# A change to a kernel

A Trainium2 kernel in raw Bass for eight cores. Each change is traced through the code before it is run; then its result is given, and at the end why.

## The inputs

From the reference program:

~~~python
D_MODEL = 1024
BATCH = 4
SEQ = 8192
DEPTH = 1
N_META = 16
GLA_HEADS = 4
GLA_DK = D_MODEL // 2
GLA_DV = D_MODEL
GLA_DKH = GLA_DK // GLA_HEADS
GLA_DVH = GLA_DV // GLA_HEADS
GLA_RANK = 16
GATE_TAU = 16.0
CHUNK = 64
META_PAD = CHUNK - N_META
CONF_CH = D_MODEL
CONF_K = 31
D_FF = 2816
FFN_K = 3
IN_WIDTHS = (GLA_DK, GLA_DK, GLA_DV, GLA_DV, GLA_RANK, 2 * CONF_CH, D_MODEL, D_MODEL)
N_IN = sum(IN_WIDTHS)
RMS_EPS = 1e-6
LN_EPS = 1e-5
def setup_inputs(seed: int = 0) -> dict:
    key = jax.random.key(seed)
    ks = jax.random.split(key, 24)
    nrm = lambda k, shape, s: jax.random.normal(k, shape, jnp.float32) * s
    return {
        "x": nrm(ks[0], (BATCH, SEQ, D_MODEL), 1.0),
        "meta_tokens": nrm(ks[1], (N_META, D_MODEL), 1.0),
        "norm_mix_g": 1.0 + nrm(ks[2], (DEPTH, D_MODEL), 0.02),
        "w_in": nrm(ks[3], (DEPTH, D_MODEL, N_IN), D_MODEL ** -0.5),
        "w_alpha_up": nrm(ks[4], (DEPTH, GLA_RANK, GLA_DK), GLA_RANK ** -0.5),
        "b_alpha": nrm(ks[5], (DEPTH, GLA_DK), 0.1),
        "gla_norm_g": 1.0 + nrm(ks[6], (DEPTH, GLA_DV), 0.02),
        "w_gla_o": nrm(ks[7], (DEPTH, GLA_DV, D_MODEL), GLA_DV ** -0.5),
        "conf_dw_w": nrm(ks[8], (DEPTH, CONF_K, CONF_CH), CONF_K ** -0.5),
        "conf_dw_b": nrm(ks[9], (DEPTH, CONF_CH), 0.02),
        "conf_ln_g": 1.0 + nrm(ks[10], (DEPTH, CONF_CH), 0.02),
        "conf_ln_b": nrm(ks[11], (DEPTH, CONF_CH), 0.02),
        "w_conf_o": nrm(ks[12], (DEPTH, CONF_CH, D_MODEL), CONF_CH ** -0.5),
        "w_out": nrm(ks[13], (DEPTH, D_MODEL, D_MODEL), D_MODEL ** -0.5),
        "norm_ffn_g": 1.0 + nrm(ks[14], (DEPTH, D_MODEL), 0.02),
        "w_up": nrm(ks[15], (DEPTH, D_MODEL, 2 * D_FF), D_MODEL ** -0.5),
        "ffn_dw_w": nrm(ks[16], (DEPTH, FFN_K, D_FF), FFN_K ** -0.5),
        "ffn_dw_b": nrm(ks[17], (DEPTH, D_FF), 0.02),
        "w_down": nrm(ks[18], (DEPTH, D_FF, D_MODEL), D_FF ** -0.5),
        "final_norm_g": 1.0 + nrm(ks[19], (D_MODEL,), 0.02),
    }
~~~

## The kernel

This version passes the check below. Parts that the changes do not touch are left out, as marked.

~~~python
import numpy as np
from contextlib import ExitStack
import concourse.bass as bass
import concourse.mybir as mybir
from concourse.bass_utils import run_bass_kernel_spmd
F32 = mybir.dt.float32
BF16 = mybir.dt.bfloat16
AF = mybir.ActivationFunctionType
ALU = mybir.AluOpType
D = 1024
NB = 3
TTM = NB * 128
DFF = 2816
NFC = DFF // 128
CK = 31
HALO = CK - 1
N_IN = 7184
RMS_EPS = 1e-6
LN_EPS = 1e-5
NSLOT = 5
NPE_TAPS = 29
NPSUM = 8
PB = 4
PT = PB * 128
R_FG, R_G1, R_GG, R_CB, R_LG, R_LB, R_G2, R_CW, R_BA, R_FF = 0, 1, 2, 3, 4, 5, 6, 7, 38, 39
NROW = 64
class Bank:
    def __init__(self, b, n):
        self.b = b
        self.n = n
class Banks:
    def __init__(self):
        self.nxt = 0
        self.held = set()
        self.count = [0] * NPSUM
        self.at = {}
    def take(self, *name, hold=False):
        while self.nxt in self.held:
            self.nxt = (self.nxt + 1) % NPSUM
        b = self.nxt
        self.nxt = (b + 1) % NPSUM
        if hold:
            self.held.add(b)
        u = Bank(b, self.count[b])
        self.count[b] += 1
        self.at[name] = u
        return u
    def free(self, u):
        self.held.discard(u.b)
def build_program(npre_blocks, nfull_blocks):
    nc = bass.Bass("TRN2", target_bir_lowering=False)
    dt = lambda name, shape, dtype, kind: nc.dram_tensor(name, shape, dtype, kind=kind).ap()
# ... lines 53 to 73 left out
    def ws_piece(W, c0, ncols=256):
        return (W[:, c0:c0 + ncols].rearrange("(k p) j -> p k j", p=128), 8, ncols)
    def as_piece(W, k0, nk, c0):
        return (W[k0 * 128:(k0 + nk) * 128, c0:c0 + 512].rearrange("(k p) j -> p k j", p=128), nk, 512)
    def add(name, spec):
        pid[name] = len(pieces)
        pieces.append(spec)
# ... lines 81 to 111 left out
    NP = len(pieces)
    wsc = nc.dram_tensor("wsc", [NP, 128, 2048], BF16, kind="Internal").ap()
# ... lines 114 to 118 left out
    NPT = npre_blocks // PB
    NFULL = nfull_blocks // NB
    v_names = [('v', g, kh) for g in range(2) for kh in range(2)]
    order = [pid[n] for n in v_names] + [pid[n] for _ in range(NFULL) for n in full_names]
    with ExitStack() as stack:
        sb = lambda name, shape, dtype: stack.enter_context(nc.sbuf_tensor(name, shape, dtype))
        sem = lambda name: stack.enter_context(nc.semaphore(name))
# ... lines 126 to 128 left out
        S32 = sb("S32", [128, 4, 256], F32)
        Sbf = sb("Sbf", [128, 4, 256], BF16)
# ... lines 131 to 134 left out
        identf = sb("identf_s", [128, 128], F32)
        maskt = sb("maskt", [128, 128], F32)
        mask4 = sb("mask4", [128, 512], BF16)
        onesb = sb("onesb", [128, 128], BF16)
        wau = sb("wau", [16, 512], BF16)
        rmask = sb("rmask", [128, TTM], F32)
        st_ss = sb("st_ss", [128, 16], F32)
        st_l = sb("st_l", [128, 16], F32)
        st_r = sb("st_r", [128, 16], F32)
        wsl = [sb(f"wsl{i}", [128, 2048], BF16) for i in range(NSLOT)]
        with ExitStack() as pre:
            psbuf = lambda name, shape, dtype: pre.enter_context(nc.sbuf_tensor(name, shape, dtype))
            px = [psbuf(f"px{i}", [128, PB, D], F32) for i in range(2)]
            pxn = [psbuf(f"pxn{i}", [128, PB, D], BF16) for i in range(4)]
            pF = psbuf("pF", [128, 8, PT], BF16)
            pwk = psbuf("pwk", [128, 2, 8, 256], BF16)
            pwa = psbuf("pwa", [128, 8, 16], BF16)
            M32 = psbuf("M32", [128, 4, D], F32)
            pkt = psbuf("pkt", [128, 4, PT], BF16)
# ... lines 154 to 164 left out
        a_e = sb("a_e", [128, 3, TTM], F32)
        a_B = sb("a_B", [128, 2, TTM], F32)
        ebt = sb("ebt", [128, 4, TTM], F32)
        enbt = sb("enbt", [128, 4, TTM], F32)
        vt = sb("vt", [128, NB, D], BF16)
        rs = sb("rs", [128, NB, D], BF16)
        cbuf = sb("cbuf", [128, 8, HALO + TTM], BF16)
        sg1 = sb("sg1", [128, 8, TTM], BF16)
        sg2 = sb("sg2", [128, 8, TTM], BF16)
        Sdec = sb("Sdec", [128, 2, 256], F32)
        kTs = sb("kTs", [128, 2, 512], BF16)
        sTs = sb("sTs", [128, 2, 512], BF16)
        junk = sb("junk", [128, 256], BF16)
        mtmp = sb("mtmp", [128, 2, TTM], F32)
        ybf = sb("ybf", [128, 2, TTM], BF16)
        ysq = sb("ysq", [128, 2, TTM], BF16)
        diagR = sb("diagR", [128, 8 * NPE_TAPS, 128], BF16)
        psb = [stack.enter_context(nc.psum_tensor(f"ps{i}", [128, 512], F32)) for i in range(NPSUM)]
        filled = [sem(f"filled{i}") for i in range(NPSUM)]
# ... lines 184 to 213 left out
        rstd_done = sem("rstd_done")
        xn_done = sem("xn_done")
        og_done = sem("og_done")
        sp_exp = sem("sp_exp")
        sp_ln = sem("sp_ln")
        scan_done = sem("scan_done")
        eb_done = sem("eb_done")
        enb_done = sem("enb_done")
        sig_done = sem("sig_done")
        Sdec_done = sem("Sdec_done")
        S_done = sem("S_done")
        Sbf_done = sem("Sbf_done")
        gss_done = sem("gss_done")
        tap_done = sem("tap_done")
        halo_done = sem("halo_done")
        stats_read = sem("stats_read")
        mu_done = sem("mu_done")
        var_done = sem("var_done")
        lnv_done = sem("lnv_done")
# ... lines 233 to 242 left out
        P = Banks()
        U = P.at
        piece_free = []
        def actT(m):
            if m < 8:
                return sg1[:, m, :]
            if m < 16:
                return sg2[:, m - 8, :]
            if m < 20:
                return qt[:, m - 16, :]
            return kt[:, m - 20, :]
        def y32(c):
            return enbt[:, c, :] if c < 4 else ebt[:, c - 4, :]
        def cv(c, r_):
            return colv[:, c, r_:r_ + 1]
        def ffv(m, v_):
            s_, c = divmod(m, 8)
            return cv(c, R_FF + v_ * 3 + s_)
# ... lines 261 to 271 left out
        CST = 16 * (1 + len(vrows))
        def full(*name):
            u = U[name]
            return filled[u.b], u.n + 1
        def empty(*name):
            u = U[name]
            return drained[u.b], u.n + 1
        def S_new(blk, h):
            return (S_done, 2 * blk + h // 2 + 1) if h % 2 == 0 else empty('dS', blk, h // 2)
        def prefix_over():
            return full('S', 3)
        def tensor_program(pe):
            seq = {'i': 0}
            def piece(name):
                i = seq['i']
                assert order[i] == pid[name], (name, i)
                seq['i'] = i + 1
                _, k, j = pieces[pid[name]]
                pe.wait_ge(piece_in[i % NSLOT], 16 * (i // NSLOT + 1))
                return wsl[i % NSLOT][:, 0:k * j].rearrange("p (k j) -> p k j", k=k)
            def take(*name, hold=False):
                u = P.take(*name, hold=hold)
                if u.n:
                    pe.wait_ge(drained[u.b], u.n)
                return u
            def wait_drained(*name):
                u = U[name]
                pe.wait_ge(drained[u.b], u.n + 1)
            def ws_matmul(u, wp, jc, src, TT):
                for k in range(8):
                    ins = pe.matmul(psb[u.b][:, 0:TT], wp[:, k, jc * 128:(jc + 1) * 128], src[:, k, 0:TT],
                                    start=(k == 0), stop=(k == 7))
                ins.then_inc(filled[u.b], 1)
            def ws_piece_done(u):
                piece_free.append((filled[u.b], u.n + 1))
# ... lines 307 to 331 left out
            def transposes(tag, g, nb, ready):
                pe.wait_ge(*ready)
                for cp in range(4):
                    u = take(tag, g, cp)
                    pst = psb[u.b][:, :].bitcast(BF16)
                    for c in (2 * cp, 2 * cp + 1):
                        for b in range(nb):
                            o_ = (c % 2) * TTM + b * 128
                            ins = pe.transpose(pst[:, o_:o_ + 128], xn[:, b, c * 128:(c + 1) * 128], identb[:, :])
                    ins.then_inc(filled[u.b], 1)
# ... lines 342 to 362 left out
            def v_proj(g, nb):
                for gg in range(2):
                    as_group(('v', g, gg), gg, [('v', gg, 0), ('v', gg, 1)], lambda kc, b: Fm[0][:, kc, :], nb, [4, 4])
            def kT_block(g, b):
                blk = NB * g + b
                u = take('kT', blk)
                pst = psb[u.b][:, :].bitcast(BF16)
                if b == 0:
                    for h in range(4):
                        wait_drained('k', g, h)
                for h in range(4):
                    ins = pe.transpose(pst[:, h * 128:(h + 1) * 128], kt[:, h, b * 128:(b + 1) * 128], identb[:, :])
                ins.then_inc(filled[u.b], 1)
            def state_block(g, b):
                blk = NB * g + b
                for hp in range(2):
                    u = take('dS', blk, hp)
                    if hp == 0:
                        wait_drained('kT', blk)
                        wait_drained('v', g, 0, b)
                        wait_drained('v', g, 1, b)
                    for hh in range(2):
                        h = 2 * hp + hh
                        ins = pe.matmul(psb[u.b][:, hh * 256:(hh + 1) * 256], kTs[:, b % 2, h * 128:(h + 1) * 128],
                                        vt[:, b, h * 256:(h + 1) * 256], start=True, stop=True)
                    ins.then_inc(filled[u.b], 1)
# ... lines 389 to 409 left out
            def p_alr(i):
                u = take('palr', i)
                if i == 0:
                    pe.wait_ge(pw_in, 48)
                for cp in range(4):
                    wait_drained('ptr', i, cp)
                for k in range(8):
                    ins = pe.matmul(psb[u.b][0:16, :], pwa[:, k, :], pF[:, k, :], start=(k == 0), stop=(k == 7))
                ins.then_inc(filled[u.b], 1)
            def p_z(i):
                if i == 0:
                    pe.wait_ge(wau_in, 16)
                wait_drained('palr', i)
                for h in range(4):
                    u = take('pz', i, h)
                    pe.matmul(psb[u.b][:, :], wau[:, h * 128:(h + 1) * 128], palr[:, :],
                              start=True, stop=True).then_inc(filled[u.b], 1)
            def p_k(i):
                for h in range(4):
                    u = take('pk', i, h)
                    for k in range(8):
                        ins = pe.matmul(psb[u.b][:, :], pwk[:, h // 2, k, (h % 2) * 128:(h % 2 + 1) * 128], pF[:, k, :],
                                        start=(k == 0), stop=(k == 7))
                    ins.then_inc(filled[u.b], 1)
            def p_kT(i):
                for h in range(4):
                    wait_drained('pk', i, h)
                for b in range(PB):
                    u = take('pkT', i, b)
                    pst = psb[u.b][:, :].bitcast(BF16)
                    for h in range(4):
                        ins = pe.transpose(pst[:, h * 128:(h + 1) * 128], pkt[:, h, b * 128:(b + 1) * 128], identb[:, :])
                    ins.then_inc(filled[u.b], 1)
            def p_M(i, half):
                if half == 0:
                    for b in range(PB):
                        wait_drained('pkT', i, b)
                for h in (2 * half, 2 * half + 1):
                    for n_ in range(2):
                        u = take('pM', i, h, n_)
                        for b in range(PB):
                            ins = pe.matmul(psb[u.b][:, :], pkT[:, b, h * 128:(h + 1) * 128],
                                            pxn[i % 4][:, b, n_ * 512:(n_ + 1) * 512], start=(b == 0), stop=(b == PB - 1))
                        ins.then_inc(filled[u.b], 1)
# ... lines 454 to 490 left out
            def head_transposes(ti):
                transposes('tru', ti, NB, (xn_done, 2 * NB * ti + NB))
            for ti in range(NFULL):
                g = ti
                TT = TTM
# ... lines 496 to 523 left out
                def gla_scores(b):
                    sl = slice(b * 128, (b + 1) * 128)
                    u = take('sc', g, b)
                    if b == 0:
                        for h in range(4):
                            wait_drained('k', g, h)
                            wait_drained('q', g, h)
                    for h in range(4):
                        ins = pe.matmul(psb[u.b][:, h * 128:(h + 1) * 128], kt[:, h, sl], qt[:, h, sl],
                                        start=True, stop=True)
                    ins.then_inc(filled[u.b], 1)
# ... lines 535 to 555 left out
                def stats_mm(c):
                    wait_drained('cv', g, c)
                    ins = pe.matmul(psb[um.b][:, 0:TT], onesb[:, :], ybf[:, c % 2, 0:TT], start=(c == 0), stop=(c == 7))
                    if c == 7:
                        ins.then_inc(filled[um.b], 1)
                    ins = pe.matmul(psb[uq.b][:, 0:TT], onesb[:, :], ysq[:, c % 2, 0:TT], start=(c == 0), stop=(c == 7))
                    if c == 7:
                        ins.then_inc(filled[uq.b], 1)
                    else:
                        ins.then_inc(stats_read, 1)
                def conv(c):
                    u = take('cv', g, c)
                    wait_drained('c1', g, c)
                    for j in range(NPE_TAPS):
                        ins = pe.matmul(psb[u.b][:, 0:TT], diagR[:, c * NPE_TAPS + j, :], cbuf[:, c, j:j + TT],
                                        start=(j == 0), stop=(j == NPE_TAPS - 1))
                    ins.then_inc(filled[u.b], 1)
                    if c >= 1:
                        stats_mm(c - 1)
# ... lines 575 to 615 left out
                def mg_src(kc, b):
                    if b == 0:
                        pe.wait_ge(mg_done, 8 * ti + kc + 1)
                    return Fm[1][:, kc, :]
# ... lines 620 to 641 left out
                def act_src(kc, b):
                    if b == 0:
                        wait_drained('ub', g, kc)
                    return actT(kc)
# ... lines 646 to 648 left out
        def scalar_program(act):
            n = {'ss': 0, 'ln': 0, 'rstd': 0}
            def rstd_chain(ncols, dim, eps, c0=0):
                act.activation(out=st_l[:, c0:c0 + ncols], in_=st_ss[:, c0:c0 + ncols], func=AF.Ln, scale=1.0 / dim,
                               bias=eps)._wait_ge(ss_done, n['ss']).then_inc(ln_done, 1)
                n['ln'] += 1
                act.activation(out=st_r[:, c0:c0 + ncols], in_=st_l[:, c0:c0 + ncols], func=AF.Exp,
                               scale=-0.5)._wait_ge(ln_done, n['ln']).then_inc(rstd_done, 1)
                n['rstd'] += 1
            def squares(hbuf, junk_of, nb, ready):
                for b in range(nb):
                    row_in = ready(b)
                    act.activation(out=junk_of(b), in_=hbuf[:, b, :], func=AF.Square,
                                   accum_out=st_ss[:, b:b + 1])._wait_ge(*row_in).then_inc(ss_done, 1)
                    n['ss'] += 1
            def scale_rows(hbuf, nb):
                for b in range(nb):
                    act.activation(out=xn[:, b, :], in_=hbuf[:, b, :], func=AF.Copy, scale=st_r[:, b:b + 1])._wait_ge(
                        rstd_done, n['rstd']).then_inc(xn_done, 1)
            def evict_transposes(tag, g, nb, grow, dst):
                n_ = nb * 128
                for cp in (0, 2):
                    u = U[tag, g, cp]
                    pst = psb[u.b][:, :].bitcast(BF16)
                    act.activation(out=dst[:, 2 * cp, 0:n_], in_=pst[:, 0:n_], func=AF.Copy,
                                   scale=cv(2 * cp, grow))._wait_ge(*full(tag, g, cp))
                    act.activation(out=dst[:, 2 * cp + 1, 0:n_], in_=pst[:, TTM:TTM + n_], func=AF.Copy,
                                   scale=cv(2 * cp + 1, grow)).then_inc(drained[u.b], 1)
            def alpha(g, TT, nb, every):
# ... lines 678 to 680 left out
                for h in range(4):
# ... lines 682 to 688 left out
                    if every:
                        act.activation(out=ebt[:, h, 0:TT], in_=a_B[:, h % 2, 0:TT], func=AF.Exp,
                                       scale=-1.0 / 16)._wait_ge(scan_done, 4 * g + h + 1).then_inc(eb_done, 1)
                    else:
                        for b in range(nb):
# ... lines 694 to 696 left out
                            if b == 0:
                                ins._wait_ge(scan_done, 4 * g + h + 1)
                        ins.then_inc(eb_done, 1)
                    act.activation(out=enbt[:, h, 0:TT], in_=a_B[:, h % 2, 0:TT], func=AF.Exp,
                                   scale=1.0 / 16).then_inc(enb_done, 1)
            def kT_evict(g, b):
                blk = NB * g + b
                u = U['kT', blk]
                if blk >= 2:
                    act.wait_ge(*full('dS', blk - 2, 1))
                act.activation(out=kTs[:, b % 2, :], in_=psb[u.b][:, :].bitcast(BF16)[:, 0:512],
                               func=AF.Copy)._wait_ge(*full('kT', blk)).then_inc(drained[u.b], 1)
            act.wait_ge(cst_in, CST)
            act.activation(out=identb[:, :], in_=identf[:, :], func=AF.Copy).then_inc(identb_done, 1)
            act.wait_ge(negb_done, 1)
            def p_squares(i, bs):
                for b in bs:
                    if b == 0:
                        if i >= 4:
                            act.wait_ge(*full('pM', i - 4, 3, 1))
                        act.wait_ge(px_in[i % 2], 16 * (i // 2 + 1))
                    c_ = 4 * (i % 2) + b
                    act.activation(out=pxn[i % 4][:, b, :], in_=px[i % 2][:, b, :], func=AF.Square,
                                   accum_out=st_ss[:, c_:c_ + 1]).then_inc(ss_done, 1)
                    n['ss'] += 1
            def p_rstd(i):
                if i >= 2:
                    act.wait_ge(pxn_done, PB * (i - 1))
                rstd_chain(PB, D, RMS_EPS, 4 * (i % 2))
            def p_softplus(i):
                for h in range(4):
                    u = U['pz', i, h]
                    if i:
                        act.wait_ge(*empty('pk', i - 1, h))
                    act.activation(out=pae[:, h, :], in_=psb[u.b][:, :], func=AF.Exp, scale=-1.0,
                                   bias=negb[:, h:h + 1])._wait_ge(*full('pz', i, h)).then_inc(drained[u.b], 1)
                    act.activation(out=pae[:, h, :], in_=pae[:, h, :], func=AF.Ln,
                                   bias=1.0)._wait_ge(*empty('pz', i, h)).then_inc(psp_ln, 1)
            def p_weights(i):
                for h in range(4):
                    act.activation(out=pae[:, h, :], in_=pcum[:, h, :], func=AF.Exp, scale=1.0 / 16,
                                   bias=pnb[:, i % 2, h:h + 1])._wait_ge(pnb_done, i + 1).then_inc(pw_done, 1)
            def p_evict_transposes(i):
                for cp in (0, 2):
                    u = U['ptr', i, cp]
                    pst = psb[u.b][:, :].bitcast(BF16)
                    act.activation(out=pF[:, 2 * cp, :], in_=pst[:, 0:PT], func=AF.Copy,
                                   scale=cv(2 * cp, R_G1))._wait_ge(*full('ptr', i, cp))
                    act.activation(out=pF[:, 2 * cp + 1, :], in_=pst[:, PT:2 * PT], func=AF.Copy,
                                   scale=cv(2 * cp + 1, R_G1)).then_inc(drained[u.b], 1)
            def p_evict_alr(i):
                u = U['palr', i]
                act.activation(out=palr[:, :], in_=psb[u.b][0:16, :],
                               func=AF.Copy)._wait_ge(*full('palr', i)).then_inc(drained[u.b], 1)
            def p_evict_kT(i):
                for b in range(PB):
                    u = U['pkT', i, b]
                    act.activation(out=pkT[:, b, :], in_=psb[u.b][:, :].bitcast(BF16)[:, 0:512],
                                   func=AF.Copy)._wait_ge(*full('pkT', i, b)).then_inc(drained[u.b], 1)
            def head_norm(ti):
                g = ti
                H = hb[g % 2]
                def ready(b):
                    if b == 0 and ti:
                        act.wait_ge(*full('tru2', g - 1, 3))
                    return x_in[g % 2], 16 * (g // 2 + 1)
                squares(H, lambda b: xn[:, b, :], NB, ready)
                rstd_chain(NB, D, RMS_EPS)
                scale_rows(H, NB)
# ... lines 766 to 785 left out
            for h in range(4):
                u = U['S', h]
                act.activation(out=Sbf[:, h, :], in_=psb[u.b][:, 0:256],
                               func=AF.Copy)._wait_ge(*full('S', h)).then_inc(Sbf0_done, 1)
            for ti in range(NFULL):
                g = ti
                TT = TTM
                H = hb[g % 2]
                alpha(g, TT, NB, True)
                for gg in range(2):
                    for b in range(NB):
                        u = U['v', g, gg, b]
                        act.activation(out=vt[:, b, gg * 512:(gg + 1) * 512], in_=psb[u.b][:, 0:512],
                                       func=AF.Copy)._wait_ge(*full('v', g, gg, b)).then_inc(drained[u.b], 1)
                for gg in range(2):
                    for b in range(NB):
# ... lines 802 to 804 left out
                for c in range(8):
                    u = U['c2', g, c]
                    if c >= 2:
                        act.wait_ge(*empty('c1', g, c - 2))
                    act.activation(out=a_B[:, c % 2, 0:TT], in_=psb[u.b][:, 0:TT],
                                   func=AF.Sigmoid)._wait_ge(*full('c2', g, c)).then_inc(drained[u.b], 1)
                for nm, sg in (('gg', sg1), ('gc', sg2)):
                    for c in range(8):
                        u = U[nm, g, c]
                        act.activation(out=sg[:, c, 0:TT], in_=psb[u.b][:, 0:TT],
                                       func=AF.Sigmoid)._wait_ge(*full(nm, g, c)).then_inc(drained[u.b], 1)
                def gla_norm(b):
                    blk = NB * g + b
                    for h in range(4):
                        if h % 2 == 0:
                            act.wait_ge(*full('o', blk, h // 2))
                        act.activation(out=Sbf[:, h, :], in_=S32[:, h, :],
                                       func=AF.Copy)._wait_ge(*S_new(blk, h)).then_inc(Sbf_done, 1)
                    for h in range(4):
                        u = U['o', blk, h // 2]
                        ins = act.activation(out=junk[:, :], in_=psb[u.b][:, (h % 2) * 256:(h % 2 + 1) * 256],
                                             func=AF.Square, accum_out=st_ss[:, h:h + 1])
                        ins._wait_ge(ss_done, n['ss']).then_inc(ss_done, 1)
                        n['ss'] += 1
                    if b:
                        act.wait_ge(*empty('o', blk - 1, 1))
                    rstd_chain(4, 256, RMS_EPS)
                def conv_evict(c):
                    u = U['cv', g, c]
                    act.activation(out=y32(c)[:, 0:TT], in_=psb[u.b][:, 0:TT], func=AF.Identity,
                                   bias=cv(c, R_CB))._wait_ge(tap_done, (CK - NPE_TAPS) * (8 * ti + c + 1))
                    if c >= 2:
                        act.wait_ge(stats_read, 7 * ti + c - 1)
                    act.activation(out=ybf[:, c % 2, 0:TT], in_=psb[u.b][:, 0:TT], func=AF.Identity, bias=cv(c, R_CB))
                    act.activation(out=ysq[:, c % 2, 0:TT], in_=psb[u.b][:, 0:TT], func=AF.Square,
                                   bias=cv(c, R_CB)).then_inc(drained[u.b], 1)
                kT_evict(g, 0)
                kT_evict(g, 1)
                gla_norm(0)
# ... lines 844 to 854 left out
                act.activation(out=a_e[:, 0, 0:TT], in_=psb[um.b][:, 0:TT],
                               func=AF.Copy)._wait_ge(*full('mean', g)).then_inc(mu_done, 1)
                act.activation(out=a_e[:, 2, 0:TT], in_=a_e[:, 1, 0:TT], func=AF.Ln,
                               bias=LN_EPS)._wait_ge(var_done, ti + 1).then_inc(lnv_done, 1)
                act.activation(out=psb[um.b][:, 0:TT], in_=a_e[:, 2, 0:TT], func=AF.Exp,
                               scale=-0.5)._wait_ge(lnv_done, ti + 1).then_inc(lrstd_done, 1)
                for c in range(8):
                    z_ = (z_done, 7 * ti + c + 1) if c < 7 else empty('msq', g)
                    act.activation(out=Fm[0][:, c, 0:TT], in_=mtmp[:, c % 2, 0:TT], func=AF.Silu, scale=cv(c, R_LG),
                                   bias=cv(c, R_LB))._wait_ge(*z_).then_inc(sc_done, 1)
                def ready2(b):
                    return empty('wo', g, 1, b)
# ... lines 867 to 872 left out
                def ff_tap2(m):
                    if NFC * ti + m >= 3:
                        act.wait_ge(silu_done, NFC * ti + m - 2)
                    act.activation(out=a_e[:, m % 3, 0:TT], in_=psb[U['ua', g, m].b][:, 2:2 + TT], func=AF.Identity,
                                   scale=ffv(m, 2), bias=ffv(m, 3))._wait_ge(*full('ua', g, m)).then_inc(tap2_done, 1)
                def ff_silu(m):
                    if m >= 2:
                        act.wait_ge(*empty('ub', g, m - 2))
                    act.activation(out=a_B[:, m % 2, 0:TT], in_=a_e[:, m % 3, 0:TT],
                                   func=AF.Silu)._wait_ge(*empty('ua', g, m)).then_inc(silu_done, 1)
                ff_tap2(0)
                for m in range(NFC):
# ... lines 885 to 893 left out
        def vector_program(dve):
            n = {'rstd': 0}
            dve.memset(vecs[0:NROW, 0, :], 0.0).then_inc(rows_zero, 1)
            dve.memset(onesb[:, :], 1.0 / D)
            dve.memset(rmask[:, :], 1.0).then_inc(misc_done, 1)
            dve.wait_ge(misc_done, 1)
            for b in range(NB):
                dve.memset(rmask[:, b * 128:b * 128 + 1], 0.0)
            dve.memset(pone[:, :], 1.0)
            dve.memset(pnb[:, :, :], 0.0)
            dve.memset(Fh[:, :, 0:2], 0.0).then_inc(zeros_done, 1)
            for c in range(8):
                u = U['vec', c]
                dve.tensor_copy(colv[:, c, :], psb[u.b][:, 0:NROW])._wait_ge(*full('vec', c)).then_inc(drained[u.b], 1)
                dve.wait_ge(drained[u.b], u.n + 1)
            dve.tensor_scalar(negb[:, :], colv[:, 0:4, R_BA], -1.0, None, ALU.mult).then_inc(negb_done, 1)
            dve.wait_ge(zeros_done, 1)
            def evict_transposes(tag, g, nb, grow, dst):
                n_ = nb * 128
                for cp in (1, 3):
                    u = U[tag, g, cp]
                    pst = psb[u.b][:, :].bitcast(BF16)
                    dve.tensor_scalar(dst[:, 2 * cp, 0:n_], pst[:, 0:n_], cv(2 * cp, grow), None,
                                      ALU.mult)._wait_ge(*full(tag, g, cp))
                    dve.tensor_scalar(dst[:, 2 * cp + 1, 0:n_], pst[:, TTM:TTM + n_], cv(2 * cp + 1, grow), None,
                                      ALU.mult).then_inc(drained[u.b], 1)
            def scans(g, TT):
                for h in range(4):
                    if 4 * g + h >= 2:
                        dve.wait_ge(enb_done, 4 * g + h - 1)
                    dve.tensor_tensor_scan(a_B[:, h % 2, 0:TT], rmask[:, 0:TT], a_e[:, h % 3, 0:TT], 0.0,
                                           ALU.mult, ALU.add)._wait_ge(sp_ln, 4 * g + h + 1).then_inc(scan_done, 1)
            def k_evict(g, TT):
                for h in range(4):
                    u = U['k', g, h]
                    dve.wait_ge(enb_done, 4 * g + h + 1)
                    dve.tensor_tensor(kt[:, h, 0:TT], psb[u.b][:, 0:TT], enbt[:, h, 0:TT],
                                      ALU.mult)._wait_ge(*full('k', g, h)).then_inc(drained[u.b], 1)
            def state_block(g, b):
                blk = NB * g + b
                for hp in range(2):
                    u = U['dS', blk, hp]
                    dve.wait_ge(*full('dS', blk, hp))
                    for hh in range(2):
                        h = 2 * hp + hh
                        el = ebt[:, h, b * 128 + 127:b * 128 + 128]
                        ins = dve.scalar_tensor_tensor(S32[:, h, :], psb[u.b][:, hh * 256:(hh + 1) * 256], el,
                                                       Sdec[:, h % 2, :], ALU.mult, ALU.add)
                        ins._wait_ge(Sdec_done, 4 * blk + h + 1)
                        if hh == 0:
                            ins.then_inc(S_done, 1)
                        else:
                            ins.then_inc(drained[u.b], 1)
            def p_scans(i):
                for h in range(4):
                    if i:
                        dve.wait_ge(pw_done, 4 * (i - 1) + h + 1)
                    dve.tensor_tensor_scan(pcum[:, h, :], pone[:, :], pae[:, h, :], 0.0, ALU.mult,
                                           ALU.add)._wait_ge(psp_ln, 4 * i + h + 1).then_inc(pscan_done, 1)
                if i:
                    dve.wait_ge(pw_done, 4 * i)
                dve.scalar_tensor_tensor(pnb[:, i % 2, :], pcum[:, :, PT - 1], -1.0 / 16, pnb[:, (i + 1) % 2, :],
                                         ALU.mult, ALU.add)._wait_ge(pscan_done, 4 * i + 4).then_inc(pnb_done, 1)
            def p_gather(i, half):
                for h in (2 * half, 2 * half + 1):
                    for n_ in range(2):
                        u = U['pM', i, h, n_]
                        cols = slice(n_ * 512, (n_ + 1) * 512)
                        if i == 0:
                            ins = dve.tensor_copy(M32[:, h, cols], psb[u.b][:, :])
                        else:
                            to = M32 if i < NPT - 1 else Mb
                            ins = dve.tensor_tensor(to[:, h, cols], psb[u.b][:, :], M32[:, h, cols], ALU.add)
                        ins._wait_ge(*full('pM', i, h, n_)).then_inc(drained[u.b], 1)
            def p_decayed_k(i):
                for h in range(4):
                    u = U['pk', i, h]
                    dve.wait_ge(pw_done, 4 * i + h + 1)
                    dve.tensor_tensor(pkt[:, h, :], psb[u.b][:, :], pae[:, h, :],
                                      ALU.mult)._wait_ge(*full('pk', i, h)).then_inc(drained[u.b], 1)
            def p_evict_transposes(i):
                for cp in (1, 3):
                    u = U['ptr', i, cp]
                    pst = psb[u.b][:, :].bitcast(BF16)
                    dve.tensor_scalar(pF[:, 2 * cp, :], pst[:, 0:PT], cv(2 * cp, R_G1), None,
                                      ALU.mult)._wait_ge(*full('ptr', i, cp))
                    dve.tensor_scalar(pF[:, 2 * cp + 1, :], pst[:, PT:2 * PT], cv(2 * cp + 1, R_G1), None,
                                      ALU.mult).then_inc(drained[u.b], 1)
            p_evict_transposes(0)
            for i in range(NPT):
# ... lines 984 to 993 left out
            for h in range(4):
                u = U['S', h]
                dve.wait_ge(Sbf0_done, h + 1)
                dve.tensor_copy(S32[:, h, :], psb[u.b][:, 0:256]).then_inc(drained[u.b], 1)
            dve.wait_ge(mask_in, 32)
            for h in range(4):
                dve.tensor_copy(mask4[:, h * 128:(h + 1) * 128], maskt[:, :]).then_inc(mask4_done, 1)
            dve.memset(cbuf[:, :, 0:HALO], 0.0)
            for ti in range(NFULL):
                g = ti
                TT = TTM
                H = hb[g % 2]
# ... lines 1006 to 1008 left out
                for h in range(4):
                    u = U['q', g, h]
                    dve.wait_ge(eb_done, 4 * g + h + 1)
                    dve.scalar_tensor_tensor(qt[:, h, 0:TT], psb[u.b][:, 0:TT], 128.0 ** -0.5, ebt[:, h, 0:TT],
                                             ALU.mult, ALU.mult)._wait_ge(*full('q', g, h)).then_inc(drained[u.b], 1)
                if ti:
                    dve.wait_ge(halo_done, ti)
                else:
                    for c in range(4, 8):
                        for j in range(NPE_TAPS):
                            dve.tensor_scalar(diagR[:, c * NPE_TAPS + j, :], identb[:, :], cv(c, R_CW + j), None,
                                              ALU.mult).then_inc(diag2_done, 1)
                for c in range(8):
                    u = U['c1', g, c]
                    dve.wait_ge(*empty('c2', g, c))
                    dve.tensor_tensor(cbuf[:, c, HALO:HALO + TT], psb[u.b][:, 0:TT], a_B[:, c % 2, 0:TT],
                                      ALU.mult)._wait_ge(*full('c1', g, c)).then_inc(drained[u.b], 1)
                def masked(b):
                    u = U['sc', g, b]
                    if b >= 2:
                        dve.wait_ge(*full('o', NB * g + b - 2, 1))
                    dve.tensor_tensor(sTs[:, b % 2, :], psb[u.b][:, 0:512], mask4[:, :],
                                      ALU.mult)._wait_ge(*full('sc', g, b)).then_inc(drained[u.b], 1)
                if ti == 0:
                    dve.wait_ge(mask4_done, 4)
                def gla_gate(b):
                    blk = NB * g + b
                    state_block(g, b)
                    dve.wait_ge(*empty('r', g, 1, b))
                    for h in range(4):
                        u = U['o', blk, h // 2]
                        ins = dve.scalar_tensor_tensor(xn[:, b, h * 256:(h + 1) * 256],
                                                       psb[u.b][:, (h % 2) * 256:(h % 2 + 1) * 256], st_r[:, h:h + 1],
                                                       rs[:, b, h * 256:(h + 1) * 256], ALU.mult, ALU.mult)
                        if h == 0:
                            ins._wait_ge(rstd_done, base + b + 1)
                        if h % 2 == 1:
                            ins.then_inc(drained[u.b], 1)
                def conv_taps(c):
                    u = U['cv', g, c]
                    for j in range(NPE_TAPS, CK):
                        prev = (tap_done, (CK - NPE_TAPS) * (8 * ti + c) + j - NPE_TAPS) if j > NPE_TAPS else full('cv', g, c)
                        dve.scalar_tensor_tensor(psb[u.b][:, 0:TT], cbuf[:, c, j:j + TT], cv(c, R_CW + j),
                                                 psb[u.b][:, 0:TT], ALU.mult, ALU.add)._wait_ge(*prev).then_inc(tap_done, 1)
                masked(0)
                masked(1)
                gla_gate(0)
                conv_taps(0)
                masked(2)
                gla_gate(1)
                conv_taps(1)
                gla_gate(2)
                conv_taps(2)
                conv_taps(3)
                evict_transposes('trog', g, NB, R_GG, Fm[1])
                for c in range(4, 8):
                    conv_taps(c)
                um = U['mean', g]
                uq = U['msq', g]
                dve.tensor_tensor(a_e[:, 1, 0:TT], psb[um.b][:, 0:TT], a_e[:, 0, 0:TT],
                                  ALU.mult)._wait_ge(mu_done, ti + 1).then_inc(nmr_done, 1)
                dve.wait_ge(*full('msq', g))
                dve.tensor_tensor(a_e[:, 1, 0:TT], psb[uq.b][:, 0:TT], a_e[:, 1, 0:TT],
                                  ALU.subtract)._wait_ge(nmr_done, 2 * ti + 1).then_inc(var_done, 1)
                dve.scalar_tensor_tensor(psb[uq.b][:, 0:TT], a_e[:, 0, 0:TT], -1.0, psb[um.b][:, 0:TT],
                                         ALU.mult, ALU.mult)._wait_ge(lrstd_done, ti + 1).then_inc(nmr_done, 1)
                dve.wait_ge(nmr_done, 2 * ti + 2)
                for c in range(8):
                    ins = dve.tensor_tensor(mtmp[:, c % 2, 0:TT], y32(c)[:, 0:TT], psb[um.b][:, 0:TT], ALU.mult)
                    if c >= 2:
                        ins._wait_ge(sc_done, 8 * ti + c - 1)
                    ins.then_inc(*((z1_done, 1) if c < 7 else (drained[um.b], 1)))
                    z1_ = (z1_done, 7 * ti + c + 1) if c < 7 else empty('mean', g)
                    ins = dve.tensor_tensor(mtmp[:, c % 2, 0:TT], mtmp[:, c % 2, 0:TT], psb[uq.b][:, 0:TT], ALU.add)
                    ins._wait_ge(*z1_).then_inc(*((z_done, 1) if c < 7 else (drained[uq.b], 1)))
                for m in range(8):
                    u = U['go', g, m]
                    dve.tensor_tensor(sg1[:, m, 0:TT], psb[u.b][:, 0:TT], sg1[:, m, 0:TT],
                                      ALU.mult)._wait_ge(*full('go', g, m)).then_inc(drained[u.b], 1)
                for m in range(8):
                    u = U['co', g, m]
# ... lines 1090 to 1093 left out
                    dve.tensor_tensor(mtmp[:, m % 2, 0:TT], psb[u.b][:, 0:TT], sg2[:, m, 0:TT],
                                      ALU.mult)._wait_ge(*full('co', g, m)).then_inc(drained[u.b], 1)
                for gg in range(2):
                    for b in range(NB):
# ... lines 1098 to 1102 left out
                def ff_taps(m):
                    n_ = NFC * ti + m
                    ua = U['ua', g, m]
                    A_ = a_e[:, m % 3, 0:TT]
                    dve.scalar_tensor_tensor(A_, psb[ua.b][:, 1:1 + TT], ffv(m, 1), A_, ALU.mult,
                                             ALU.add)._wait_ge(tap2_done, n_ + 1).then_inc(ff_done, 1)
                    dve.scalar_tensor_tensor(A_, psb[ua.b][:, 0:TT], ffv(m, 0), A_, ALU.mult,
                                             ALU.add)._wait_ge(ff_done, n_ + 1).then_inc(drained[ua.b], 1)
                def ff_gate(m):
                    ub = U['ub', g, m]
                    dve.wait_ge(*full('ub', g, m))
                    dve.tensor_tensor(actT(m)[:, 0:TT], psb[ub.b][:, 0:TT], a_B[:, m % 2, 0:TT],
                                      ALU.mult)._wait_ge(silu_done, NFC * ti + m + 1).then_inc(drained[ub.b], 1)
                for m in range(NFC):
                    ff_taps(m)
# ... lines 1118 to 1130 left out
                for b in range(NB):
                    dve.scalar_tensor_tensor(H[:, b, :], H[:, b, :], st_r[:, b:b + 1], fgb[:, :], ALU.mult,
                                             ALU.mult)._wait_ge(rstd_done, base + (5 if last else 6)).then_inc(y_ready, 1)
        def gpsimd_program(pool):
            pool.dma_start(out=wau[:, :], in_=w_au[:, :]).then_inc(wau_in, 16)
            def cast(gi):
                for p_i, (src, k, j) in enumerate(pieces):
                    if cast_group[p_i] == gi:
                        pool.dma_start(out=wsc[p_i][:, 0:k * j].rearrange("p (k j) -> p k j", k=k),
                                       in_=src).then_inc(cast_done[gi], 16)
            taps = [(c, j) for c in range(4) for j in range(NPE_TAPS)]
            def diags(lo, hi):
                for c, j in taps[lo:hi]:
                    pool.tensor_scalar(diagR[:, c * NPE_TAPS + j, :], identb[:, :], cv(c, R_CW + j), 0.0, ALU.mult,
                                       ALU.add).then_inc(diag_done, 1)
            def p_scale(i):
                for b in range(PB):
                    c_ = 4 * (i % 2) + b
                    ins = pool.tensor_scalar(pxn[i % 4][:, b, :], px[i % 2][:, b, :], st_r[:, c_:c_ + 1], 0.0, ALU.mult,
                                             ALU.add)
                    if b == 0:
                        ins._wait_ge(rstd_done, i + 1)
                    ins.then_inc(pxn_done, 1)
            def decays(g, b):
                blk = NB * g + b
                for h in range(4):
                    el = ebt[:, h, b * 128 + 127:b * 128 + 128]
                    if b == 0:
                        pool.wait_ge(eb_done, 4 * g + h + 1)
                    if blk:
                        pool.wait_ge(*S_new(blk - 1, h))
                    elif h == 0:
                        pool.wait_ge(*empty('S', 3))
                    ins = pool.tensor_scalar(Sdec[:, h % 2, :], S32[:, h, :], el, 0.0, ALU.mult, ALU.add)
                    if 4 * blk + h >= 2:
                        ins._wait_ge(*S_new(blk if h >= 2 else blk - 1, (h - 2) % 4))
                    ins.then_inc(Sdec_done, 1)
            cast(0)
            pool.wait_ge(identb_done, 1)
            pool.wait_ge(negb_done, 1)
            cast(1)
            p_scale(0)
            cast(2)
            p_scale(1)
            for i in range(NPT):
                if i + 2 < NPT:
                    p_scale(i + 2)
                cast(i + 3)
            pool.wait_ge(*prefix_over())
            rest = ncast - NPT - 3
            per = -(-len(taps) // rest)
            for r_ in range(rest):
                cast(NPT + 3 + r_)
                diags(per * r_, per * r_ + per)
            for ti in range(NFULL):
                g = ti
                TT = TTM
                for b in range(NB):
                    decays(g, b)
                pool.tensor_copy(cbuf[:, :, 0:HALO], cbuf[:, :, TT:TT + HALO])._wait_ge(
                    tap_done, (CK - NPE_TAPS) * 8 * (ti + 1)).then_inc(halo_done, 1)
                for m in range(8):
                    pool.tensor_tensor(Fm[1][:, m, 0:TT], mtmp[:, m % 2, 0:TT], sg1[:, m, 0:TT],
                                       ALU.add)._wait_ge(*empty('co', g, m)).then_inc(mg_done, 1)
                pool.tensor_copy(Fh[:, :, 0:2], Fh[:, :, TT:TT + 2])._wait_ge(
                    *full('ua', g, NFC - 1)).then_inc(u2_tail, 1)
        def sync_program(sp):
            st = {'i': 0}
            def stream(upto):
                while st['i'] < min(upto, len(order)):
                    i = st['i']
                    p = order[i]
                    n_ = pieces[p][1] * pieces[p][2]
                    if i < 4 + NP:
                        sp.wait_ge(cast_done[cast_group[p]], cast_total[cast_group[p]])
                    if i >= NSLOT:
                        s_, v_ = piece_free[i - NSLOT]
                        sp.wait_ge(s_, v_)
                    sp.dma_start(out=wsl[i % NSLOT][:, 0:n_], in_=wsc[p][:, 0:n_]).then_inc(piece_in[i % NSLOT], 16)
                    st['i'] = i + 1
            def load(g):
                if g == 1:
                    u = U['vec', 7]
                    sp.wait_ge(filled[u.b], u.n + 1)
                if g >= 2:
                    sp.wait_ge(y_out[g % 2], 16 * ((g - 2) // 2 + 1))
                sp.dma_start(out=hb[g % 2][:, :, :],
                             in_=xf[g * TTM:(g + 1) * TTM, :].rearrange("(b p) d -> p b d", p=128)).then_inc(x_in[g % 2], 16)
            def p_load(i):
                r_ = (NPT - 1 - i) * PT
                if i >= 2:
                    sp.wait_ge(pxn_done, PB * (i - 1))
                sp.dma_start(out=px[i % 2][:, :, :],
                             in_=xp[r_:r_ + PT, :].rearrange("(b p) d -> p b d", p=128)).then_inc(px_in[i % 2], 16)
# ... lines 1225 to 1255 left out
            def _(e):
                tensor_program(e)
            @block.scalar
            def _(e):
                scalar_program(e)
            @block.vector
            def _(e):
                vector_program(e)
            @block.gpsimd
            def _(e):
                gpsimd_program(e)
            @block.sync
            def _(e):
                sync_program(e)
    return nc
NPRE_BLOCKS = 32
NFULL_BLOCKS = 33
_CACHE = {}
def make_core_inputs(inputs, npre, nfull, cores=None):
    x = np.asarray(inputs["x"], dtype=np.float32)
    B, S, _ = x.shape
# ... lines 1277 to 1302 left out
def kernel(**inputs):
    x = np.asarray(inputs["x"])
    B, S, _ = x.shape
# ... lines 1306 to 1319 left out
~~~

## The check

Each version is built for the chip and then run in the instruction-level simulator with its race detector on. The run must end, and the outputs must be finite and agree with the reference within bounds. A version can fail by a data race, a semaphore race, a deadlock, NaN or inf, wrong values, a read of memory that it has not written, or a refusal by the build. The simulator fills memory that was never written with NaN and refuses most reads of bytes that still belong to an earlier tile. The race detector takes semaphore waits and drains, with what follows from them, as order. Queue order serves between TensorE's matmuls and transposes, except in the row-tile case below; on another engine it does not order a compute instruction's write after an earlier compute instruction's read, whatever the distance. It also counts as data races, when nothing orders them, two engines on one PSUM bank and 32-partition quadrant, reads included; two matmuls from different row tiles of one tiling mode into one bank and quadrant; and two Pool instructions in which different Q7 cores both read or both write the same 16 partitions, the cores being counted from each operand's start partition. A wait on an engine's compute instruction covers its earlier compute instructions. Most reads of SBUF or PSUM bytes last written under another tensor's name are refused, padding included.

## Change 1, to the kernel above

~~~diff
--- before.py
+++ after.py
@@ -141,6 +141,7 @@
         st_ss = sb("st_ss", [128, 16], F32)
         st_l = sb("st_l", [128, 16], F32)
         st_r = sb("st_r", [128, 16], F32)
+        elast = sb("elast", [128, 4], F32)
         wsl = [sb(f"wsl{i}", [128, 2048], BF16) for i in range(NSLOT)]
         with ExitStack() as pre:
             psbuf = lambda name, shape, dtype: pre.enter_context(nc.sbuf_tensor(name, shape, dtype))
@@ -171,7 +172,6 @@
         cbuf = sb("cbuf", [128, 8, HALO + TTM], BF16)
         sg1 = sb("sg1", [128, 8, TTM], BF16)
         sg2 = sb("sg2", [128, 8, TTM], BF16)
-        Sdec = sb("Sdec", [128, 2, 256], F32)
         kTs = sb("kTs", [128, 2, 512], BF16)
         sTs = sb("sTs", [128, 2, 512], BF16)
         junk = sb("junk", [128, 256], BF16)
@@ -220,7 +220,7 @@
         eb_done = sem("eb_done")
         enb_done = sem("enb_done")
         sig_done = sem("sig_done")
-        Sdec_done = sem("Sdec_done")
+        elast_done = sem("elast_done")
         S_done = sem("S_done")
         Sbf_done = sem("Sbf_done")
         gss_done = sem("gss_done")
@@ -818,8 +818,8 @@
                     for h in range(4):
                         if h % 2 == 0:
                             act.wait_ge(*full('o', blk, h // 2))
-                        act.activation(out=Sbf[:, h, :], in_=S32[:, h, :],
-                                       func=AF.Copy)._wait_ge(*S_new(blk, h)).then_inc(Sbf_done, 1)
+                        act.activation(out=Sbf[:, h, :], in_=S32[:, h, :], func=AF.Copy,
+                                       scale=ebt[:, h, b * 128 + 127:b * 128 + 128])._wait_ge(*S_new(blk, h)).then_inc(Sbf_done, 1)
                     for h in range(4):
                         u = U['o', blk, h // 2]
                         ins = act.activation(out=junk[:, :], in_=psb[u.b][:, (h % 2) * 256:(h % 2 + 1) * 256],
@@ -831,6 +831,8 @@
                     rstd_chain(4, 256, RMS_EPS)
                 def conv_evict(c):
                     u = U['cv', g, c]
+                    if c == 4:
+                        act.wait_ge(elast_done, ti + 1)
                     act.activation(out=y32(c)[:, 0:TT], in_=psb[u.b][:, 0:TT], func=AF.Identity,
                                    bias=cv(c, R_CB))._wait_ge(tap_done, (CK - NPE_TAPS) * (8 * ti + c + 1))
                     if c >= 2:
@@ -901,6 +903,7 @@
                 dve.memset(rmask[:, b * 128:b * 128 + 1], 0.0)
             dve.memset(pone[:, :], 1.0)
             dve.memset(pnb[:, :, :], 0.0)
+            dve.memset(elast[:, :], 1.0)
             dve.memset(Fh[:, :, 0:2], 0.0).then_inc(zeros_done, 1)
             for c in range(8):
                 u = U['vec', c]
@@ -933,15 +936,15 @@
                 blk = NB * g + b
                 for hp in range(2):
                     u = U['dS', blk, hp]
-                    dve.wait_ge(*full('dS', blk, hp))
                     for hh in range(2):
                         h = 2 * hp + hh
-                        el = ebt[:, h, b * 128 + 127:b * 128 + 128]
-                        ins = dve.scalar_tensor_tensor(S32[:, h, :], psb[u.b][:, hh * 256:(hh + 1) * 256], el,
-                                                       Sdec[:, h % 2, :], ALU.mult, ALU.add)
-                        ins._wait_ge(Sdec_done, 4 * blk + h + 1)
+                        el = ebt[:, h, b * 128 - 1:b * 128] if b else elast[:, h:h + 1]
+                        if blk:
+                            dve.wait_ge(*S_new(blk - 1, h))
+                        ins = dve.scalar_tensor_tensor(S32[:, h, :], S32[:, h, :], el,
+                                                       psb[u.b][:, hh * 256:(hh + 1) * 256], ALU.mult, ALU.add)
                         if hh == 0:
-                            ins.then_inc(S_done, 1)
+                            ins._wait_ge(*full('dS', blk, hp)).then_inc(S_done, 1)
                         else:
                             ins.then_inc(drained[u.b], 1)
             def p_scans(i):
@@ -1033,6 +1036,8 @@
                     dve.wait_ge(mask4_done, 4)
                 def gla_gate(b):
                     blk = NB * g + b
+                    if b == 0 and ti:
+                        dve.wait_ge(elast_done, ti)
                     state_block(g, b)
                     dve.wait_ge(*empty('r', g, 1, b))
                     for h in range(4):
@@ -1057,7 +1062,9 @@
                 masked(2)
                 gla_gate(1)
                 conv_taps(1)
+                dve.wait_ge(*S_new(NB * g + NB - 1, 3))
                 gla_gate(2)
+                dve.tensor_copy(elast[:, :], ebt[:, :, TT - 1]).then_inc(elast_done, 1)
                 conv_taps(2)
                 conv_taps(3)
                 evict_transposes('trog', g, NB, R_GG, Fm[1])
@@ -1151,20 +1158,6 @@
                     if b == 0:
                         ins._wait_ge(rstd_done, i + 1)
                     ins.then_inc(pxn_done, 1)
-            def decays(g, b):
-                blk = NB * g + b
-                for h in range(4):
-                    el = ebt[:, h, b * 128 + 127:b * 128 + 128]
-                    if b == 0:
-                        pool.wait_ge(eb_done, 4 * g + h + 1)
-                    if blk:
-                        pool.wait_ge(*S_new(blk - 1, h))
-                    elif h == 0:
-                        pool.wait_ge(*empty('S', 3))
-                    ins = pool.tensor_scalar(Sdec[:, h % 2, :], S32[:, h, :], el, 0.0, ALU.mult, ALU.add)
-                    if 4 * blk + h >= 2:
-                        ins._wait_ge(*S_new(blk if h >= 2 else blk - 1, (h - 2) % 4))
-                    ins.then_inc(Sdec_done, 1)
             cast(0)
             pool.wait_ge(identb_done, 1)
             pool.wait_ge(negb_done, 1)
@@ -1185,8 +1178,6 @@
             for ti in range(NFULL):
                 g = ti
                 TT = TTM
-                for b in range(NB):
-                    decays(g, b)
                 pool.tensor_copy(cbuf[:, :, 0:HALO], cbuf[:, :, TT:TT + HALO])._wait_ge(
                     tap_done, (CK - NPE_TAPS) * 8 * (ti + 1)).then_inc(halo_done, 1)
                 for m in range(8):
~~~

### Trace

**Step 1. The diff, hunk by hunk.**
- Allocation: `elast` [128, 4] F32 is added before `wsl`; `Sdec` [128, 2, 256] F32 goes.
- Semaphores: `Sdec_done` is replaced by `elast_done`.
- ACT `gla_norm`: the `Sbf` copy of `S32` gains `scale=ebt[:, h, b*128+127 : b*128+128]`.
- ACT `conv_evict`: at c == 4, a wait on `elast_done` for ti+1.
- DVE prologue: `elast` is set to 1.0 before the `Fh` memset.
- DVE `state_block`: S32 = S32·el_prev + dS in place, with el from `elast` at b = 0, and a wait on `S_new(blk - 1, h)`; the `full('dS')` wait moves onto the hh == 0 instruction.
- DVE `gla_gate`: at b == 0 and ti > 0, a wait on `elast_done` for ti.
- DVE main list: `dve.wait_ge(*S_new(NB * g + NB - 1, 3))` before `gla_gate(2)`; a copy into `elast` after it.
- Pool: `decays` and its calls go.

**Step 2. Is the arithmetic the same?** Formerly S' = dS·el + S·el, so S' = (S + dS)·el. The new buffer holds U_b = U_{b-1}·el_{b-1} + dS_b, and `Sbf` receives U_b·el_b. For b = 0 of tile 0, `elast` is 1.0 and U starts as the prefix state. For b = 1, el is ebt column 127; for b = 2, column 255; for the next tile's b = 0, `elast` is column 383 (TT - 1). These match the former state at every block.

**Step 3. Are the new operands legal and initialised?** The `scalar_tensor_tensor` takes S32 from SBUF, a [128, 1] SBUF scalar and a single PSUM tensor, within the limit of one PSUM tensor input. `ebt[:, :, TT - 1]` is [128, 4], as is `elast`. The ACT scale is a [128, 1] pointer, which the engine accepts. `elast` grows 16 bytes while `Sdec` frees 2048 per partition, so space does not arise. The memset of `elast` precedes the `Fh` memset that increments `zeros_done`, and `dve.wait_ge(zeros_done, 1)` closes its visibility.

**Step 4. What waits left with `decays`?** The list is: `eb_done` for 4g+h+1, `S_new(blk - 1, h)`, `empty('S', 3)`, and the slot wait on `Sdec`.
- `eb_done`: DVE waits for `eb_done` up to 4g+4 while evicting q, before any `state_block`. That covers DVE reads of `ebt`.
- `S_new(blk - 1, h)`: now on DVE itself.
- `empty('S', 3)`: at blk = 0 the first `state_block` reads S32 written by an earlier DVE copy, and the Trainium skill says DVE's drain does not make a same-engine read-after-write safe. The line `dve.wait_ge(mask4_done, 4)` at ti == 0 stands before `gla_gate(0)`; those increments come from DVE instructions after the S32 copies, so this wait covers them.
- The slot wait guarded a buffer that no longer exists.

**Step 5. Can DVE overwrite S32 while ACT still copies it to `Sbf`?** For blk 1, `gla_gate(0)` on DVE waited for `rstd_done` at base + 1. ACT issues that rstd chain after the four `Sbf` copies of `gla_norm(0)`, and a wait on a later ACT instruction covers earlier ones. The ACT scale read of `ebt` follows `S_new`, which follows DVE's `eb_done` waits, so ACT's own earlier writes are ordered too.

**Step 6. The waits in `state_block` for blk = 1.** `S_new(0, 0)` is (`S_done`, 1), incremented by blk 0, hp 0, hh 0. `S_new(0, 1)` is `empty('dS', 0, 0)`, incremented by hh 1 of the same pair. `S_new(0, 2)` is (`S_done`, 2). `S_new(0, 3)` is `empty('dS', 0, 1)`. All four increments stand earlier on DVE's queue, in `gla_gate(0)`. These can be met. The `full('dS')` wait sits on hh 0, before hh 1 can read the bank on the same in-order queue.

**Step 7. Can the wait before `gla_gate(2)` be met?** At ti = 0, g = 0, NB = 3: `S_new(NB * g + NB - 1, 3)` is `S_new(2, 3)`. Since h = 3 is odd, this returns `empty('dS', 2, 1)`, that is, `drained[u.b]` at u.n + 1 for the bank that holds dS of block 2, heads 2 and 3.

Which instruction makes the (u.n + 1)-th increment? Each use of a bank is drained once, and `take` on TensorE waits for `drained[u.b]` to reach u.n before this use. The drain for this use is `ins.then_inc(drained[u.b], 1)` in `state_block(0, 2)`, hp = 1, hh = 1. `state_block(0, 2)` is called only from `gla_gate(2)`.

The printed order on DVE is: `gla_gate(1)`, `conv_taps(1)`, the wait, `gla_gate(2)`. So the increment stands behind the wait on the one DVE queue.

**Step 8. Could another increment reach that value?** A later user of the same bank must first pass `pe.wait_ge(drained[u.b], u.n)` in `take` with its own, larger count, which needs this drain already. Users before it give exactly u.n. The `S_done` counter is not involved, because h = 3 is odd. The index also cannot be read as the previous block: NB·g + NB - 1 = 2 is the very block `gla_gate(2)` treats. DVE stops here at the first tile.

**Step 9. What else stops?** ACT in `gla_norm(2)` waits on `S_new(2, 0)` = (`S_done`, 5), whose increment also lies in `state_block(0, 2)`. `conv_evict(4)` waits for `elast_done` at 1, set by the copy behind the stuck wait. Pool waits for `tap_done` at 16, while DVE gave 4. TensorE stops in `stats_mm(2)`, which waits for ACT to drain `cv` 2. No engine can free DVE.

**Step 10. The remaining places.** The `ebt` overwrite through `y32(4)` is guarded by the `elast_done` wait on ACT, and the cross-tile read of `elast` by the wait in `gla_gate(0)`. Lines left out, such as `gla_out` and `alpha`, cannot add an increment that DVE itself owes here without breaking the bank counts.

**Step 11. Weighing.** The steps before the wait show no race on the printed lines in tile 0. The wait in step 7 is on DVE's own later increment and cannot be met on any schedule. The run is expected to stop in the first full tile, with DVE waiting for ever.

Verdict before the run: it deadlocks (chance of passing: 2 in 100).

### Result

The version deadlocked.

~~~text
DeadlockException: Deadlock detected!
simulate(): machine quiescent with 19 timeline(s) still parked — deadlock:
  core 0 I-22063: parked on SemWait { wait: SyncWait { sync_type: semaphore, id: 180, ant_name: Some("S_done"), wait_mode: sem_ge_imm, wait_value: Some(5), wait_reg: None }, receive_overhead_ns: 8 }
  core 0 I-2243: parked on SemWait { wait: SyncWait { sync_type: semaphore, id: 109, ant_name: Some("drained1"), wait_mode: sem_ge_imm, wait_value: Some(39), wait_reg: None }, receive_overhead_ns: 12 }
  core 0 I-25388: parked on SemWait { wait: SyncWait { sync_type: semaphore, id: 108, ant_name: Some("drained0"), wait_mode: sem_ge_imm, wait_value: Some(39), wait_reg: None }, receive_overhead_ns: 11 }
  core 0 I-28440: parked on SemWait { wait: SyncWait { sync_type: semaphore, id: 183, ant_name: Some("tap_done"), wait_mode: sem_ge_imm, wait_value: Some(16), wait_reg: None }, receive_overhead_ns: 35 }
[cut]
~~~

## Trying a fix

Step 7 found it: DVE waits for the drain that `gla_gate(2)` itself makes. In the printed part, `S_done` 5 is ACT's `S_new(2, 0)` and `tap_done` 16 is Pool's; the list is cut before any DVE line. The wait must stand after `gla_gate(2)`, before the `elast` copy.

~~~diff
--- before.py
+++ after.py
@@ -1063,6 +1063,6 @@
                 gla_gate(1)
                 conv_taps(1)
+                gla_gate(2)
                 dve.wait_ge(*S_new(NB * g + NB - 1, 3))
-                gla_gate(2)
                 dve.tensor_copy(elast[:, :], ebt[:, :, TT - 1]).then_inc(elast_done, 1)
                 conv_taps(2)
~~~

After `gla_gate(2)` the drain is already issued, so the wait can be met; the copy then sets `elast_done`, for which ACT waits in `conv_evict(4)`. Reads of `elast` in block 0 end before the waits of block 1, so overwriting it is ordered, and `elast_done` covers the reads of `ebt` before `y32(4)`. No count changes. The main risk is a later fault that the stop hid, such as an ordering that a left-out line took from `decays`. Chance of passing: 88 in 100.

The patched version passed the check.

The run confirms that the moved wait can be met; the patched version was not run on a chip. It cures the fault and keeps the whole change. "The wait must stand after `gla_gate(2)`" is too strong: `state_block(g, 1)` already waits for `S_new(NB * g, 3)`, after the last reads of `elast`, so the wait could also go. No other place needs mending. That the list is cut before any DVE line is not supported: the printed part has waits for `drained0` and `drained1` at 39 without naming their engines. The blocks stand in the order tensor, scalar, vector, gpsimd, sync, and I-25388 (`drained0`) lies between ACT's I-22063 and Pool's I-28440, so it is probably DVE's. The bank of `dS` for block 2 cannot be counted from the printed lines.

## Why change 1 failed

VectorE's queue is strict FIFO, as the Trainium skill states, so a wait whose only increment stands later on that queue never ends. Before the change, DVE's `state_block` waited for `Sdec_done` from Pool, and the `S_new` waits for DVE's updates stood on Pool and ACT, so none of these was a wait of DVE on its own later increment. A chip would hang too: the skill lists unsatisfiable semaphore waits among the causes of kernel hangs (not run).

The trace in hindsight. Steps 7 and 8 decided it and hold: the first placed the needed increment, the second excluded any other. Step 9's figures recount: 2·2 + 0 + 1 = 5, and 2·8 = 16 against 2·2 = 4. Step 5 relies on `base`, whose definition is left out, and step 10 on unprinted `gla_out` and `alpha`. The trace named no second fault, and none showed: the pass of the patched version settles, for the simulator, the `elast`, `ebt` and S32 doubts of steps 3 to 6 and 10.

To carry over. When a wait is added ahead of a call on an in-order engine queue, expand its index for the first trip and check that the increment it needs does not lie inside that call or later on the same queue.
